# A change to a kernel

A Trainium2 kernel in raw Bass. Each change is traced through the code before it is run; then its result is given, and at the end why.

## The inputs

From the reference program:

~~~python
D_MODEL = 1024
BATCH = 1
SEQ = 1024
DEPTH = 1
N_HEADS_A = 16
N_KV_A = 2
HEAD_DIM_A = 64
GROUP_A = N_HEADS_A // N_KV_A
CMP_BLOCK = 32
CMP_STRIDE = 16
CMP_HIDDEN = 128
SEL_BLOCK = 64
SEL_TOPK = 16
WINDOW = 512
Q_BLOCK = 128
N_HEADS_R = 4
KEY_DIM_R = 128
VAL_DIM_R = 256
RET_CHUNK = 128
D_FF = ((8 * D_MODEL + 767) // 768) * 256
ROPE_THETA = 10000.0
EPS = 1e-6
NEG = -1e30
BIG = 1e9
W_Q_A = N_HEADS_A * HEAD_DIM_A
W_KV_A = 3 * 2 * N_KV_A * HEAD_DIM_A
W_G_A = 3 * N_HEADS_A
W_Q_R = N_HEADS_R * KEY_DIM_R
W_K_R = N_HEADS_R * KEY_DIM_R
W_V_R = N_HEADS_R * VAL_DIM_R
W_G_R = N_HEADS_R * VAL_DIM_R
W_MERGE = 2 * D_MODEL
IN_WIDTHS = (W_Q_A, W_KV_A, W_G_A, W_Q_R, W_K_R, W_V_R, W_G_R, W_MERGE)
IN_SPLITS = tuple(int(v) for v in np.cumsum(IN_WIDTHS)[:-1])
N_IN = sum(IN_WIDTHS)
kernel_name = "nsa_retention_gated_hybrid_block"
_drawn_inputs = setup_inputs
def setup_inputs(seed: int = 0) -> dict:
    key = jax.random.key(seed)
    ks = jax.random.split(key, 20)
    f32 = jnp.float32
    L = DEPTH
    nrm = lambda k, shape, s: jax.random.normal(k, shape, f32) * s
    gain = lambda k: 1.0 + 0.1 * jax.random.normal(k, (L, D_MODEL), f32)
    cmp_in = CMP_BLOCK * HEAD_DIM_A
    return {
        "x": jax.random.normal(ks[0], (BATCH, SEQ, D_MODEL), f32),
        "g_pre_mix": gain(ks[1]),
        "w_in": nrm(ks[2], (L, D_MODEL, N_IN), D_MODEL ** -0.5),
        "cmp_pos_k": nrm(ks[3], (L, CMP_BLOCK, HEAD_DIM_A), 0.1),
        "cmp_w1_k": nrm(ks[4], (L, cmp_in, CMP_HIDDEN), cmp_in ** -0.5),
        "cmp_w2_k": nrm(ks[5], (L, CMP_HIDDEN, HEAD_DIM_A), CMP_HIDDEN ** -0.5),
        "cmp_pos_v": nrm(ks[6], (L, CMP_BLOCK, HEAD_DIM_A), 0.1),
        "cmp_w1_v": nrm(ks[7], (L, cmp_in, CMP_HIDDEN), cmp_in ** -0.5),
        "cmp_w2_v": nrm(ks[8], (L, CMP_HIDDEN, HEAD_DIM_A), CMP_HIDDEN ** -0.5),
        "w_branch_a": nrm(ks[9], (L, N_HEADS_A * HEAD_DIM_A, D_MODEL), (N_HEADS_A * HEAD_DIM_A) ** -0.5),
        "w_branch_b": nrm(ks[10], (L, N_HEADS_R * VAL_DIM_R, D_MODEL), (N_HEADS_R * VAL_DIM_R) ** -0.5),
        "w_out": nrm(ks[11], (L, D_MODEL, D_MODEL), D_MODEL ** -0.5),
        "g_post_mix": gain(ks[12]),
        "g_pre_ffn": gain(ks[13]),
        "w_ffn_gate": nrm(ks[14], (L, D_MODEL, D_FF), D_MODEL ** -0.5),
        "w_ffn_up": nrm(ks[15], (L, D_MODEL, D_FF), D_MODEL ** -0.5),
        "w_ffn_down": nrm(ks[16], (L, D_FF, D_MODEL), D_FF ** -0.5),
        "g_post_ffn": gain(ks[17]),
    }
def setup_inputs(seed=0):
    import zlib
    import numpy as np
    out = dict(_drawn_inputs(seed))
    spreads = {}
    factors = {'cmp_pos_k': 8.0}
    for name, (base, spread) in spreads.items():
        noise = np.random.default_rng([zlib.crc32(name.encode()), seed]).standard_normal(out[name].shape)
        drawn = base * np.exp(spread * noise) if base else spread * noise
        out[name] = __import__('jax').numpy.asarray(drawn.astype(out[name].dtype))
    for name, factor in factors.items():
        out[name] = (out[name] * factor).astype(out[name].dtype)
    return out
~~~

## The kernel

This version passes the check below. Parts that the changes do not touch are left out, as marked.

~~~python
from contextlib import ExitStack
import concourse.bass as bass
from concourse import mybir
F32 = mybir.dt.float32
FR = mybir.dt.float32r
ALU = mybir.AluOpType
ACT = mybir.ActivationFunctionType
AX = mybir.AxisListType
P = 128
S = 1024
D = 1024
KC = D // P
SC = S // P
HALF = 512
DH = 64
KV = 2
NCMP = 64
RH = 4
DV = 256
# ... lines 20 to 23 left out
PAIRS = 8
# ... lines 25 to 27 left out
B_PAIR = B_Q0 + 1
B_WB = B_PAIR + 3 * PAIRS
# ... lines 30 to 33 left out
def groups_of(qi):
    sel = [("sel", kb, kb * P) for kb in range(qi + 1)]
# ... lines 36 to 38 left out
def layer(nc, x_d, wst_d, norm_d, rope_a_d, rope_r_d, ret_d, mask_d, w1_d, pos_d, w2k_d, w2v_d, out_d):
# ... lines 40 to 42 left out
    with ExitStack() as ctx:
        def sem(name):
            return ctx.enter_context(nc.semaphore(name))
        def tile(scope, name, shape, dt=F32):
            return scope.enter_context(nc.sbuf_tensor(name, [P, *shape], dt))
        XH = tile(ctx, "act_hi", [KC, S], FR)
        XL = tile(ctx, "act_lo", [KC, S], FR)
# ... lines 50 to 52 left out
        ident = tile(ctx, "ident", [P])
# ... lines 54 to 58 left out
        ps = ctx.enter_context(nc.psum_tensor("ps", [P, 8, HALF], F32))
# ... lines 60 to 84 left out
        R = tile(scr, "ret_state", [DV])
        Rh = tile(scr, "ret_state_hi", [2, DV], FR)
        Rl = tile(scr, "ret_state_lo", [2, DV], FR)
# ... lines 88 to 92 left out
        rrs = tile(scr, "ret_rstd", [SC])
        scr.close()
        sca = ExitStack()
# ... lines 96 to 102 stand in the diff
        kcl = tile(sca, "cmp_keys_lo", [KV, NCMP], FR)
        vch = tile(sca, "cmp_values_hi", [KV, DH], FR)
        vcl = tile(sca, "cmp_values_lo", [KV, DH], FR)
        gates = tile(sca, "gates", [SC, 48])
        qhi = tile(sca, "q_hi", [S], FR)
        qlo = tile(sca, "q_lo", [S], FR)
        maskr = tile(sca, "masks_r", [2 * P + SC * NCMP], FR)
        identr = tile(sca, "ident_r", [P], FR)
        scf = ExitStack()
        maskf = tile(scf, "masks_f32", [2 * P + SC * NCMP + 1])
        fraw = tile(scf, "kv_raw", [2, S])
        fswp = tile(scf, "kv_swapped", [S])
        kcs = tile(scf, "cmp_in_k", [KV, S + 16])
        vcs = tile(scf, "cmp_in_v", [KV, S + 16])
        w1 = tile(scf, "cmp_w1", [2, 16, P])
        w2k = tile(scf, "cmp_w2_k_twice", [P])
        w2v = tile(scf, "cmp_w2_v", [DH])
        pos = tile(scf, "cmp_pos", [2, 16])
        hb = tile(scf, "cmp_bias", [2])
# ... lines 122 to 143 stand in the diff
        ring2 = tile(scm, "loaded_rows", [2, S])
        mt = tile(scm, "merge_gate", [2, S])
        scm1 = ExitStack()
        YH = tile(scm1, "mix_hi", [KC, S], FR)
        YL = tile(scm1, "mix_lo", [KC, S], FR)
        tmp = tile(scm1, "branch_gated", [S])
        scm1.close()
        xn2 = tile(scm, "x_mid_normed", [2, D])
        sg = tile(scm, "silu_gate", [S])
        ff = tile(scm, "ffn_hidden", [S])
        FH = tile(scm, "ffn_hidden_hi", [2, S], FR)
        FL = tile(scm, "ffn_hidden_lo", [2, S], FR)
# ... lines 156 to 169 left out
        block = ctx.enter_context(nc.Block())
        def matmul3(out, wh_, wl_, xh_, xl_, first, last):
            nc.tensor.matmul(out, wh_, xh_, start=first, stop=False)
            nc.tensor.matmul(out, wh_, xl_, start=False, stop=False)
            return nc.tensor.matmul(out, wl_, xh_, start=False, stop=last)
        def t_job(pe, slot, n, xh, xl, bank, k_ready=None):
            pe.wait_ge(block_split, n)
            for k in range(KC):
# ... lines 178 to 180 left out
                for w, x in ((w_h, xh), (w_h, xl), (w_l, xh)):
                    for half in range(2):
                        mm = nc.tensor.matmul(ps[:, bank + half, :], w, x[:, k, half * HALF:(half + 1) * HALF],
                                              start=(k == 0 and w is w_h and x is xh),
                                              stop=(k == KC - 1 and w is w_l))
            mm.then_inc(blocks_multiplied, 1)
        s1_sq, s1_ms, s1_rms, s1_rstd = sem("s1_sq"), sem("s1_ms"), sem("s1_rms"), sem("s1_rstd")
        s1_xn, s1_tr, s1_hi, s1_lo = sem("s1_xn"), sem("s1_tr"), sem("s1_hi"), sem("s1_lo")
        def norm_T_act(act, hi, tr, hi_sem):
            for t in range(2 * SC):
                s, g = divmod(t, 2)
                act.wait_ge(tr, t + 1)
                nc.scalar.activation(hi[:, 4 * g:4 * g + 4, s * P:(s + 1) * P],
                                     ps[:, t % 4, :].rearrange("p (k n) -> p k n", k=4), ACT.Copy).then_inc(hi_sem, 1)
# ... lines 195 to 204 left out
        def norm_lo(dve, s, hi, lo, hi_sem, lo_sem):
            for g in range(2):
                t = 2 * s + g
                dve.wait_ge(hi_sem, t + 1)
                at = (slice(None), slice(4 * g, 4 * g + 4), slice(s * P, (s + 1) * P))
                nc.vector.tensor_tensor(lo[at], ps[:, t % 4, :].rearrange("p (k n) -> p k n", k=4),
                                        hi[at].bitcast(F32), ALU.subtract).then_inc(lo_sem, 1)
        def norm_T_pe(pe, rows, xn_sem, tr, lo_sem):
            for t in range(2 * SC):
# ... lines 214 to 217 left out
                for k in range(4):
                    mm = nc.tensor.transpose(ps[:, t % 4, k * P:(k + 1) * P],
# ... lines 220 to 373 left out
        def ret_dve(dve):
# ... lines 375 to 377 left out
            with dve.Fori(0, RH) as h:
# ... lines 379 to 440 left out
                for e in range(2):
                    for q in range(2):
                        dve.wait_ge(r_yt, h * 4 + (2 * e + q + 1))
                        at = slice(q * HALF, (q + 1) * HALF)
# ... lines 445 to 447 left out
        a_vcs, a_kcs, a_kk = sem("a_cmp_v_in"), sem("a_cmp_k_in"), sem("a_keys_placed")
        a_pad, a_mask = sem("a_pad"), sem("a_mask")
        a_hi, a_lo, a_vh, a_vl = sem("a_key_hi"), sem("a_key_lo"), sem("a_value_hi"), sem("a_value_lo")
# ... lines 451 to 457 left out
        def fixed_pe(pe):
# ... lines 459 to 463 left out
            for j in range(4):
                pe.wait_ge(block_split, B_KV + 5 + j)
                for k2 in range(2):
                    k = 2 * j + k2
                    for s in range(SC):
                        if k == 0 and s % 2 == 0:
                            pe.wait_ge(a_raw, s // 2 + 1)
                        at = slice(k2 * HALF, k2 * HALF + 304)
                        mm = matmul3(ps[:, bank_of(s), 0:304], XH[:, k, s * P:(s + 1) * P], XL[:, k, s * P:(s + 1) * P],
                                     wh[:, j % 2, at], wl[:, j % 2, at], k == 0, k == KC - 1)
                mm.then_inc(blocks_multiplied, 1)
# ... lines 475 to 478 left out
            for t, (src, ready) in enumerate(((kcs, a_kcs), (vcs, a_vcs))):
                pe.wait_ge(ready, 64)
                for jj in range(16):
                    mm = nc.tensor.matmul(ps[:, 4 + t, 0:P].rearrange("p (v n) -> p v n", v=KV), w1[:, t, jj, :],
                                          src[:, :, 2 * jj:2 * jj + 16 * (NCMP - 1) + 1:16],
                                          start=(jj == 0), stop=(jj == 15))
                mm.then_inc(a_mlp, 1)
                for jj in range(16):
                    mm = nc.tensor.matmul(ps[:, 6, t:t + 1], w1[:, t, jj, :], pos[:, t, jj:jj + 1],
                                          start=(jj == 0), stop=(jj == 15))
                mm.then_inc(a_mlp, 1)
# ... lines 490 to 494 left out
            for v in range(KV):
                mm = nc.tensor.matmul(ps[0:NCMP, 0, v * DH:(v + 1) * DH], hid[:, 1, v * NCMP:(v + 1) * NCMP], w2v[:],
                                      start=True, stop=True)
            mm.then_inc(a_cmp, 1)
# ... lines 499 to 502 left out
        def place_cmp(act, dst, src, done):
            for v in range(KV):
                act.dma_start(dst[0:64, v, 0:S], src[64 * v:64 * v + 64, :]).then_inc(done, 16)
                act.dma_start(dst[64:128, v, 0:S - 1], src[64 * v:64 * v + 64, 1:S]).then_inc(done, 16)
        def place_keys(act, br):
# ... lines 508 to 514 stand in the diff
            act.wait_ge(r_y_stored, 16 * (RH + 1))
            for dst, src in ((acos[:], rope_a_d[0]), (asin[:], rope_a_d[1]), (maskf[:], mask_d),
# ... lines 517 to 519 left out
            nc.scalar.activation(fraw[:, 0, :], two_banks(4), ACT.Copy).then_inc(a_raw, 1)
            act.wait_ge(a_raw, 1)
            swap32(act, fswp, fraw[:, 0, :], a_swp)
            act.wait_ge(blocks_multiplied, B_KV + 2)
            nc.scalar.activation(fraw[:, 1, :], two_banks(6), ACT.Copy).then_inc(a_raw, 1)
# ... lines 525 to 530 left out
            nc.scalar.activation(fraw[:, 0, :], two_banks(0), ACT.Copy).then_inc(a_raw, 1)
            act.wait_ge(a_raw, 3)
            swap32(act, fswp, fraw[:, 0, :], a_swp)
            act.wait_ge(blocks_multiplied, B_KV + 4)
            act.wait_ge(a_vcs, 64)
            nc.scalar.activation(fraw[:, 1, :], two_banks(2), ACT.Copy).then_inc(a_raw, 1)
            act.wait_ge(a_rope, 6)
            nc.scalar.activation(qhi[:], fraw[:, 0, :], ACT.Copy).then_inc(a_hi, 1)
            act.wait_ge(a_raw, 4)
            swap32(act, fswp, fraw[:, 1, :], a_swp)
            act.wait_ge(a_hi, 1)
# ... lines 542 to 548 stand in the diff
            place_keys(act, 1)
            act.wait_ge(blocks_multiplied, B_KV + 8)
            for g, b in ((0, 4), (1, 0)):
                nc.scalar.activation(Vh[:, 4 * g:4 * g + 4, :], ps[:, b:b + 4, 0:256], ACT.Copy).then_inc(a_vh, 1)
            for g, b in ((0, 4), (1, 0)):
                act.wait_ge(a_vl, g + 1)
                nc.scalar.activation(gates[:, 4 * g:4 * g + 4, :], ps[:, b:b + 4, 256:304], ACT.Sigmoid)\
                    .then_inc(a_gate, 1)
            for t in range(2):
                act.wait_ge(a_mlp, 4)
                nc.scalar.activation(hb[:, t:t + 1], ps[:, 6, t:t + 1], ACT.Copy).then_inc(a_hb, 1)
# ... lines 560 to 563 left out
            nc.scalar.activation(kch[:].rearrange("p v n -> p (v n)"), ps[:, 7, 0:P], ACT.Copy).then_inc(a_chi, 1)
# ... lines 565 to 567 left out
        def rope_dve(x, y, count):
            nc.vector.tensor_tensor(x, x, acos[:], ALU.mult).then_inc(a_rope, 1)
            nc.vector.tensor_tensor(y, y, asin[:], ALU.mult).then_inc(a_rope, 1)
            nc.vector.wait_ge(a_rope, count + 2)
            nc.vector.tensor_tensor(x, x, y, ALU.add).then_inc(a_rope, 1)
        def fixed_dve(dve):
# ... lines 574 to 580 left out
            nc.vector.tensor_copy(identr[:], ident[:]).then_inc(a_mask, 1)
            dve.wait_ge(a_swp, 64)
            rope_dve(fraw[:, 0, :], fswp[:], 0)
# ... lines 584 to 600 stand in the diff
                                    kch[:].rearrange("p v n -> p (v n)").bitcast(F32), ALU.subtract).then_inc(a_clo, 1)
            dve.wait_ge(a_chi, 2)
            nc.vector.tensor_tensor(vcl[0:NCMP].rearrange("p v n -> p (v n)"), ps[0:NCMP, 0, 0:P],
                                    vch[0:NCMP].rearrange("p v n -> p (v n)").bitcast(F32), ALU.subtract)\
                .then_inc(a_clo, 1)
            nc.vector.memset(Pw[:, :, 5 * P + NCMP:6 * P], 0.0).then_inc(a_pad, 1)
        UNITS = 2 * SC
        GROUPS = [groups_of(u // 2) for u in range(UNITS)]
        GOFF = [sum(len(g) for g in GROUPS[:u]) for u in range(UNITS + 1)]
# ... lines 610 to 622 stand in the diff
        att_s, att_mx, att_nm, att_exp = sem("att_scores"), sem("att_max"), sem("att_neg_max"), sem("att_exp")
        att_tr, att_hi, att_lo, att_pv = sem("att_turned"), sem("att_pt_hi"), sem("att_pt_lo"), sem("att_pv")
        att_c, att_og, att_y = sem("att_weights"), sem("att_gated_sem"), sem("att_y_rows")
        att_yt, att_yc, y_stored = sem("att_y_turned"), sem("att_y_copied"), sem("y_att_stored")
        def fill_pe(pe, base, done, slot0, m0, m1):
            for m in range(m0, m1):
                blk, half, r = m // 48, m // 24 % 2, m % 24
                k, pas = divmod(r, 3)
                slot = (slot0 + blk) % 2
                if r == 0:
                    if half == 0:
                        pe.wait_ge(block_split, base + (blk + 1))
                    pe.wait_ge(fill_out, done + (2 * blk + half))
                w = (wl if pas == 2 else wh)[:, slot, k * P:(k + 1) * P]
                x = (XL if pas == 1 else XH)[:, k, half * HALF:(half + 1) * HALF]
# ... lines 638 to 647 stand in the diff
                    nc.tensor.matmul(out[:, col:col + w], identr[:], m, start=False, stop=False)
# ... lines 649 to 662 stand in the diff
                a, b = (lo + 4 * g) * P, (lo + min(nb, 4 * g + 4)) * P
# ... lines 664 to 709 stand in the diff
            pe.wait_ge(block_split, B_Q0 + 1)
            for half in range(2):
                for k in range(KC):
                    if half == 1 and k == 0:
                        pe.wait_ge(fill_out, 1)
                    w_h, w_l = wh[:, 0, k * P:(k + 1) * P], wl[:, 0, k * P:(k + 1) * P]
                    at = slice(half * HALF, (half + 1) * HALF)
# ... lines 717 to 744 stand in the diff
            blk, half = divmod(j, 2)
            at = slice(half * HALF, (half + 1) * HALF)
            if half == 0:
                act.wait_ge(fill_half, n * 3 + (blk + 2))
            else:
                act.wait_ge(blocks_multiplied, n * 3 + (B_PAIR + blk + 1))
            if blk == 0:
# ... lines 752 to 757 stand in the diff
                nc.scalar.activation(fm[:], ps[:, F_BANK, :], ACT.Copy).then_inc(fill_out, 1)
                act.wait_ge(fill_out, n * 6 + (2 * blk + half + 3))
# ... lines 760 to 770 stand in the diff
            else:
                act.wait_ge(att_nm, n * 32 + (2 * u + 2))
# ... lines 773 to 798 stand in the diff
            nc.scalar.sem_inc(y_stored, 16)
            act.wait_ge(a_pad, 7)
            for half in range(2):
# ... lines 802 to 805 left out
                nc.scalar.activation(raw[:, half * HALF:(half + 1) * HALF], ps[:, F_BANK, :], ACT.Copy)\
                    .then_inc(fill_out, 1)
# ... lines 808 to 838 stand in the diff
                nc.vector.reduce_max(mx[:, p, 1:2], two_banks(0)[:, 0:(qi + 1) * P], AX.X).then_inc(att_mx, 1)
                dve.wait_ge(att_mx, n * 48 + (3 * u + 1))
                nc.vector.tensor_scalar(nm[:, p, 1:2], mx[:, p, 1:2], -ATT_SCALE, None, ALU.mult).then_inc(att_nm, 1)
            else:
                w = (min(qi, 4) + 1) * P
                dve.wait_ge(att_s, n * 32 + (2 * u + 2))
                nc.vector.reduce_max(mx[:, p, 2:3], two_banks(2)[:, 0:w], AX.X).then_inc(att_mx, 1)
                nc.vector.reduce_max(mx[:, p, 0:1], ps[:, 3, P:P + NCMP], AX.X).then_inc(att_mx, 1)
# ... lines 847 to 901 stand in the diff
            tt(qhi[:], raw[:], zero[:].to_broadcast([P, S]), ALU.add).then_inc(q_steps, 1)
            pool.wait_ge(q_steps, r * 4 + 4)
# ... lines 904 to 910 stand in the diff
                for kv in range(KV):
                    n = i * 2 + kv
                    for j in range(3):
                        if j == 2:
                            rope_pool(pool, n + 1)
                            pool.wait_ge(q_asm, n * 64 + 64)
                            rope_pool_split(pool, n + 1)
                        b = B_PAIR + 1 + 3 * kv + j
# ... lines 919 to 933 left out
        def merge_job(pe, slot, n, xh, xl, bank, ready):
            pe.wait_ge(block_split, n)
            for k in range(KC):
                pe.wait_ge(m_lo, ready + k + 1)
                w_h, w_l = wh[:, slot, k * P:(k + 1) * P], wl[:, slot, k * P:(k + 1) * P]
                for w, x in ((w_h, xh), (w_h, xl), (w_l, xh)):
                    for half in range(2):
                        mm = nc.tensor.matmul(ps[:, bank + half, :], w, x[:, k, half * HALF:(half + 1) * HALF],
                                              start=(k == 0 and w is w_h and x is xh),
                                              stop=(k == KC - 1 and w is w_l))
            mm.then_inc(blocks_multiplied, 1)
        def merge_act(act):
            act.wait_ge(q_asm, (PAIRS + 1) * 64)
            act.wait_ge(y_stored, (PAIRS + 1) * 16)
            act.wait_ge(m_stored, (4 * PAIRS + 1) * 16)
# ... lines 949 to 952 left out
            def split_y(k):
                act.wait_ge(m_ld[k % 2], 16 * (k // 2 + 1))
                dst = YH if k < KC else XH
                nc.scalar.activation(dst[:, k % KC, :], ring2[:, k % 2, :], ACT.Copy).then_inc(m_hi, 1)
# ... lines 957 to 1071 left out
        def ffn_gate_up_pe(pe, c, b, slot, first=False):
# ... lines 1073 to 1078 left out
        def ffn_down_pe(pe, c, odd, b, slot, first=False):
# ... lines 1080 to 1132 left out
        def ffn_add_dve(dve, c, down_block, t, first=False):
# ... lines 1134 to 1170 left out
        def _(sp):
# ... lines 1172 to 1183 left out
        def _(pool):
            nc.gpsimd.memset(zero[:], 0.0).then_inc(zero_set, 1)
            pool.wait_ge(zero_set, 1)
            def split(slot, b, loads, reused=True):
# ... lines 1188 to 1193 left out
                nc.gpsimd.tensor_tensor(wl[:, slot, :], wraw[:, slot, :], wh[:, slot, :].bitcast(F32),
                                        ALU.subtract).then_inc(block_split, 1)
# ... lines 1196 to 1201 left out
            first = B_WB + 1
# ... lines 1203 to 1207 left out
        def _(pe):
# ... lines 1209 to 1214 left out
        def _(act):
            act.dma_start(ident[:], norm_d[4, :, 0:P]).then_inc(consts_loaded, 16)
# ... lines 1217 to 1223 left out
        def _(dve):
# ... lines 1225 to 1229 left out
def kernel(**inputs):
# ... lines 1231 to 1237 left out
    wq, wkv, wg, wqr, wkr, wvr, wgr, wm = (w_in[:, e - w:e] for e, w in zip(ends, widths))
    def t_blocks(w):
        return list(w.reshape(KC, P, -1, P).transpose(2, 1, 0, 3).reshape(-1, P, 1024))
    def row_blocks(w, n):
        per = 1024 // n
        return list(w.reshape(KC // per, per, P, n).transpose(0, 2, 1, 3).reshape(-1, P, 1024))
# ... lines 1244 to 1250 stand in the diff
    for h in range(RH):
        blocks += row_blocks(wvr[:, h * DV:(h + 1) * DV], DV) + [qr[h], kr[h], gr[2 * h], gr[2 * h + 1]]
    blocks += [kv[0], kv[1], kv[2], kv[4]] + row_blocks(vsg, HALF)
    blocks.append(q[0])
    for n in range(PAIRS):
        blocks += [q[order[min(n + 1, PAIRS - 1)]], m[KC + n], m[n]]
    blocks += t_blocks(a["w_branch_b"][0])
    blocks += t_blocks(a["w_branch_a"][0].reshape(PAIRS, P, D)[order].reshape(D, D))
# ... lines 1259 to 1309 left out
    for name in arrays:
        arrays[name] = np.ascontiguousarray(arrays[name])
        args.append(nc.dram_tensor(name, arrays[name].shape, F32, kind="ExternalInput").ap())
    args.append(nc.dram_tensor("out", (S, D), F32, kind="ExternalOutput").ap())
# ... lines 1314 to 1316 left out
~~~

## The check

Each version is built for the chip and then run in the instruction-level simulator with its race detector on. The run must end, and the outputs must be finite and agree with the reference within bounds. A version can fail by a data race, a semaphore race, a deadlock, NaN or inf, wrong values, a read of memory that it has not written, or a refusal by the build. The simulator fills memory that was never written with NaN and refuses most reads of bytes that still belong to an earlier tile.

## Change 1, to the kernel above

~~~diff
--- before.py
+++ after.py
@@ -96,7 +96,7 @@
         acos = tile(sca, "att_cos", [S])
         asin = tile(sca, "att_sin", [S])
         kk = tile(sca, "keys_hi_twice", [2, KV, S], FR)
-        kl = tile(sca, "keys_lo", [2, KV, S], FR)
+        kl = tile(sca, "keys_lo", [2, S], FR)
         Vh = tile(sca, "values_hi", [SC, 2 * KV * DH], FR)
         Vl = tile(sca, "values_lo", [SC, 2 * KV * DH], FR)
         kch = tile(sca, "cmp_keys_hi", [KV, NCMP], FR)
@@ -122,22 +122,22 @@
         hid = fswp[:, 0:2 * P].rearrange("p (t n) -> p t n", t=2)
         scf.close()
         raw = tile(sca, "q_raw", [S])
-        swp = tile(sca, "q_swapped", [S])
-        qst = tile(sca, "q_hi_over_lo", [2, S], FR)
+        swp = qlo[:].bitcast(F32)
+        qst = tile(sca, "q_hi_over_lo", [2, 2, S], FR)
         Ps = tile(sca, "probs_sel", [2, S])
         Pw = tile(sca, "probs_win_cmp", [2, 6 * P])
-        PTh = tile(sca, "probs_T_hi", [2, HALF], FR)
-        PTl = tile(sca, "probs_T_lo", [2, HALF], FR)
+        PTh = tile(sca, "probs_T_hi", [3, HALF], FR)
+        PTl = tile(sca, "probs_T_lo", [3, HALF], FR)
         fm = tile(sca, "merge_half", [HALF])
         yT = tile(sca, "att_y_T", [S])
         yn = tile(sca, "att_y", [2, P])
-        og = tile(sca, "att_gated", [3, 2, DH])
+        og = tile(sca, "att_gated", [3, DH])
         mx = tile(sca, "row_max", [2, 3])
         nm = tile(sca, "neg_max", [2, 3])
-        ls = tile(sca, "row_sum", [2, 3, 2])
-        lm = tile(sca, "row_sum_held", [6])
-        li = tile(sca, "row_sum_inv", [6])
-        rg = tile(sca, "row_weight", [6])
+        ls = tile(sca, "row_sum", [2, 3])
+        lm = tile(sca, "row_sum_held", [2, 3])
+        li = tile(sca, "row_sum_inv", [2, 3])
+        rg = tile(sca, "row_weight", [2, 3])
         sca.close()
         scm = ExitStack()
         x2 = tile(scm, "x_mid", [SC, D])
@@ -508,7 +508,6 @@
             for v in range(KV):
                 for a in range(2):
                     act.dma_start(kk[64 * a:64 * a + 64, br, v, :].bitcast(F32), qhi[64 * v:64 * v + 64, :].bitcast(F32)).then_inc(a_kk, 16)
-                act.dma_start(kl[0:64, br, v, :].bitcast(F32), qlo[64 * v:64 * v + 64, :].bitcast(F32)).then_inc(a_kk, 16)
         def two_banks(b):
             return ps[:, b:b + 2, :].rearrange("p a n -> p (a n)")
         def fixed_act(act):
@@ -542,7 +541,7 @@
             act.wait_ge(a_lo, 1)
             place_keys(act, 0)
             act.wait_ge(a_rope, 9)
-            act.wait_ge(a_kk, 96)
+            act.wait_ge(a_kk, 64)
             nc.scalar.activation(qhi[:], fraw[:, 1, :], ACT.Copy).then_inc(a_hi, 1)
             act.wait_ge(a_hi, 2)
             act.wait_ge(a_lo, 2)
@@ -584,17 +583,17 @@
             dve.wait_ge(a_swp, 128)
             rope_dve(fraw[:, 0, :], fswp[:], 3)
             dve.wait_ge(a_hi, 1)
-            nc.vector.tensor_tensor(qlo[:], fraw[:, 0, :], qhi[:].bitcast(F32), ALU.subtract).then_inc(a_lo, 1)
+            nc.vector.tensor_tensor(kl[:, 0, :], fraw[:, 0, :], qhi[:].bitcast(F32), ALU.subtract).then_inc(a_lo, 1)
             dve.wait_ge(a_swp, 192)
             rope_dve(fraw[:, 1, :], fswp[:], 6)
             dve.wait_ge(a_hi, 2)
-            nc.vector.tensor_tensor(qlo[:], fraw[:, 1, :], qhi[:].bitcast(F32), ALU.subtract).then_inc(a_lo, 1)
+            nc.vector.tensor_tensor(kl[:, 1, :], fraw[:, 1, :], qhi[:].bitcast(F32), ALU.subtract).then_inc(a_lo, 1)
             for g, b in ((0, 4), (1, 0)):
                 dve.wait_ge(a_vh, g + 1)
                 nc.vector.tensor_tensor(Vl[:, 4 * g:4 * g + 4, :], ps[:, b:b + 4, 0:256],
                                         Vh[:, 4 * g:4 * g + 4, :].bitcast(F32), ALU.subtract).then_inc(a_vl, 1)
             dve.wait_ge(a_gate, 2)
-            first = gates[:, 0, :].rearrange("p (n b h) -> p n b h", b=3, h=2)[:, :, 0, :]
+            first = gates[:, 0, :].rearrange("p (m b) -> p m b", b=3)[:, :, 0]
             nc.vector.tensor_scalar(first, first, maskf[:, VALID:VALID + 1], None, ALU.mult).then_inc(a_gv, 1)
             dve.wait_ge(a_chi, 1)
             nc.vector.tensor_tensor(kcl[:].rearrange("p v n -> p (v n)"), ps[:, 7, 0:P],
@@ -610,13 +609,20 @@
         NG = GOFF[-1]
         FILL = 3 * 48
         BR = {"cmp": 0, "sel": 1, "win": 2}
-        TURNS = []
-        for u_ in range(UNITS):
-            TURNS += [("g", GOFF[u_] + g_) for g_ in range(len(GROUPS[u_]))]
-            if u_ >= 2 and u_ % 2 == 0:
-                TURNS.append(("y", u_ // 2 - 1))
-        TURNS.append(("y", SC - 1))
-        assert NG % 2 == 0 and len(TURNS) % 2 == 0
+        UNIT_OF = [u_ for u_ in range(UNITS) for _ in GROUPS[u_]]
+        WIN0 = [len([g_ for g_ in GROUPS[u_] if g_[0][0] == "sel"]) for u_ in range(UNITS)]
+        assert NG % 2 == 0
+        SHARE = [9 - 1.7 * len(g_) for gs in GROUPS for g_ in gs]
+        FILL_TO, FILL_AT = [], []
+        for s_ in range(NG):
+            last_ = FILL_TO[-1] if s_ else 0
+            want_ = int((FILL - 24) * sum(SHARE[:s_ + 1]) / sum(SHARE) + 0.5)
+            FILL_TO.append(min(want_, (last_ // 24 + 1) * 24))
+            if FILL_TO[-1] % 24 == 0 and FILL_TO[-1] > last_:
+                FILL_AT.append(s_)
+        assert len(FILL_AT) == 5 and FILL_AT[-1] < NG and FILL_TO[-1] == FILL - 24
+        GATED_AT = [GOFF[u_ + 1] + 2 for u_ in range(UNITS)]
+        Y_AT = [GOFF[2 * q_ + 2] + 4 for q_ in range(SC)]
         O_BANK, F_BANK, T_BANK = 6, 7, 4
         q_swp, q_steps, q_roped, q_asm = sem("q_swapped"), sem("q_rope_steps"), sem("q_roped"), sem("q_placed")
         fill_half, fill_out, m_stored = sem("fill_half"), sem("fill_out"), sem("merge_logits_stored")
@@ -638,10 +644,11 @@
                 mm = nc.tensor.matmul(ps[:, F_BANK, :], w, x, start=(r == 0), stop=(r == 23))
                 if r == 23:
                     mm.then_inc(blocks_multiplied if half else fill_half, 1)
-        def scores_pe(pe, n, kv, u):
-            qi, h = divmod(u, 2)
-            q2 = qst[:, h, qi * P:(qi + 1) * P]
-            q1 = qst[0:64, h, qi * P:(qi + 1) * P]
+        def scores_pe(pe, n, kv0, u, part):
+            kv, (qi, h) = (kv0 + u // UNITS) % KV, divmod(u % UNITS, 2)
+            q2 = qst[:, kv, h, qi * P:(qi + 1) * P]
+            own = slice(64 * kv, 64 * kv + 64)
+            q1 = qst[own, kv, h, qi * P:(qi + 1) * P]
             def block(out, k_hi, k_lo, masks):
                 nc.tensor.matmul(out, q2, k_hi, start=True, stop=False)
                 for col, w, m in masks:
@@ -649,14 +656,14 @@
                 return nc.tensor.matmul(out, q1, k_lo, start=False, stop=True)
             diag, edge = maskr[:, 0:P], maskr[:, P:2 * P]
             if u >= 1:
-                pe.wait_ge(att_exp, n * 48 + (3 * u - 2))
-            for g in range(qi // 4 + 1):
-                a, b = g * HALF, min((g + 1) * HALF, (qi + 1) * P)
-                mm = block(ps[:, g, 0:b - a], kk[:, 0, kv, a:b], kl[0:64, 0, kv, a:b],
-                           [(qi % 4 * P, P, diag)] if g == qi // 4 else [])
-            mm.then_inc(att_s, 1)
-            if u >= 1:
-                pe.wait_ge(att_exp, n * 48 + 3 * u)
+                pe.wait_ge(att_exp, n * 48 + (3 * u - 2 if part == 0 else 3 * u))
+            if part == 0:
+                for g in range(qi // 4 + 1):
+                    a, b = g * HALF, min((g + 1) * HALF, (qi + 1) * P)
+                    mm = block(ps[:, g, 0:b - a], kk[:, 0, kv, a:b], kl[own, 0, a:b],
+                               [(qi % 4 * P, P, diag)] if g == qi // 4 else [])
+                mm.then_inc(att_s, 1)
+                return
             lo = max(0, qi - 4)
             nb = qi - lo + 1
             for g in range((nb + 3) // 4):
@@ -664,46 +671,43 @@
                 masks = [(0, P, edge)] if qi >= 4 and g == 0 else []
                 if g == (nb - 1) // 4:
                     masks.append(((nb - 1) % 4 * P, P, diag))
-                block(ps[:, 2 + g, 0:b - a], kk[:, 1, kv, a:b], kl[0:64, 1, kv, a:b], masks)
-            block(ps[:, 3, P:P + NCMP], kch[:, kv, :], kcl[0:64, kv, :],
+                block(ps[:, 2 + g, 0:b - a], kk[:, 1, kv, a:b], kl[own, 1, a:b], masks)
+            block(ps[:, 3, P:P + NCMP], kch[:, kv, :], kcl[own, kv, :],
                   [(0, NCMP, maskr[:, CMPM + qi * NCMP:CMPM + (qi + 1) * NCMP])]).then_inc(att_s, 1)
-        def bank_free(pe, n, turn):
-            if turn >= 2:
-                kind, i = TURNS[turn - 2]
-                pe.wait_ge(att_lo if kind == "g" else att_yc, n * (NG if kind == "g" else SC) + (i + 1))
-        def turn_pe(pe, n, u, g):
-            turn = TURNS.index(("g", GOFF[u] + g))
-            group = GROUPS[u][g]
+        def turn_pe(pe, n, s):
+            u = UNIT_OF[s]
+            group = GROUPS[u][s - GOFF[u]]
             pe.wait_ge(att_exp, n * 48 + (3 * u + (1 if group[0][0] == "sel" else 3)))
-            bank_free(pe, n, turn)
+            if s >= 2:
+                pe.wait_ge(att_lo, n * NG + (s - 1))
             for j, (kind, _, col) in enumerate(group):
                 probs = Ps if kind == "sel" else Pw
-                mm = nc.tensor.transpose(ps[:, T_BANK + turn % 2, j * P:(j + 1) * P],
+                mm = nc.tensor.transpose(ps[:, T_BANK + s % 2, j * P:(j + 1) * P],
                                          probs[:, u % 2, col:col + P], ident[:])
             mm.then_inc(att_tr, 1)
-        def pv_pe(pe, n, kv, u, g):
+        def pv_pe(pe, n, kv, s):
+            u = UNIT_OF[s]
             qi, h = divmod(u, 2)
-            seq = GOFF[u] + g
-            if g == 0 and h == 0 and qi >= 1:
-                pe.wait_ge(att_og, n * SC + qi)
-            pe.wait_ge(att_lo, n * NG + (seq + 1))
+            if s == GOFF[u] and u >= 2:
+                pe.wait_ge(att_og, n * UNITS + (u - 1))
+            pe.wait_ge(att_lo, n * NG + (s + 1))
             last_kb = {"sel": qi, "win": qi, "cmp": None}
-            for j, (kind, kb, _) in enumerate(GROUPS[u][g]):
+            for j, (kind, kb, _) in enumerate(GROUPS[u][s - GOFF[u]]):
                 first = kind == "cmp" or kb == (0 if kind == "sel" else max(0, qi - 4))
-                out = ps[:, O_BANK, (BR[kind] * 2 + h) * DH:(BR[kind] * 2 + h + 1) * DH]
+                out = ps[:, O_BANK, (h * 3 + BR[kind]) * DH:(h * 3 + BR[kind] + 1) * DH]
                 if kind == "cmp":
                     v_h, v_l = vch[:, kv, :], vcl[:, kv, :]
                 else:
                     at = slice((BR[kind] - 1) * P + kv * DH, (BR[kind] - 1) * P + (kv + 1) * DH)
                     v_h, v_l = Vh[:, kb, at], Vl[:, kb, at]
-                mm = matmul3(out, PTh[:, seq % 2, j * P:(j + 1) * P], PTl[:, seq % 2, j * P:(j + 1) * P], v_h, v_l,
+                mm = matmul3(out, PTh[:, s % 3, j * P:(j + 1) * P], PTl[:, s % 3, j * P:(j + 1) * P], v_h, v_l,
                              first, kb == last_kb[kind])
             mm.then_inc(att_pv, 1)
         def y_pe(pe, n, qi):
-            turn = TURNS.index(("y", qi))
-            pe.wait_ge(att_y, n * SC + (qi + 1))
-            bank_free(pe, n, turn)
-            nc.tensor.transpose(ps[:, T_BANK + turn % 2, 0:P], yn[:, qi % 2, :], ident[:]).then_inc(att_yt, 1)
+            pe.wait_ge(att_y, n * UNITS + (2 * qi + 2))
+            if qi >= 1:
+                pe.wait_ge(att_yc, n * SC + qi)
+            nc.tensor.transpose(ps[:, O_BANK, 6 * DH:8 * DH], yn[:, qi % 2, :], ident[:]).then_inc(att_yt, 1)
         def att_pe(pe):
             fixed_pe(pe)
             pe.wait_ge(a_clo, 2)
@@ -717,28 +721,36 @@
                     mm = matmul3(ps[:, F_BANK, :], w_h, w_l, XH[:, k, at], XL[:, k, at], k == 0, k == KC - 1)
                 mm.then_inc(blocks_multiplied if half else fill_half, 1)
             pe.wait_ge(a_mask, 2)
-            pe.wait_ge(a_kk, 192)
+            pe.wait_ge(a_kk, 128)
+            pe.wait_ge(a_lo, 2)
             pe.wait_ge(a_pad, 7)
+            pe.wait_ge(q_asm, 64)
+            for part in range(2):
+                scores_pe(pe, 0, 0, 0, part)
             with pe.Fori(0, PAIRS // 2) as i:
                 for kv in range(KV):
                     n = i * 2 + kv
-                    pe.wait_ge(q_asm, n * 64 + 64)
-                    scores_pe(pe, n, kv, 0)
-                    filled = 0
-                    for u in range(UNITS):
-                        if u + 1 < UNITS:
-                            scores_pe(pe, n, kv, u + 1)
-                        ng = len(GROUPS[u])
-                        turn_pe(pe, n, u, 0)
-                        for g in range(ng):
-                            if g + 1 < ng:
-                                turn_pe(pe, n, u, g + 1)
-                            upto = FILL * (GOFF[u] + g + 1) // NG
-                            fill_pe(pe, n * 3 + B_PAIR, n * 6 + 2, (B_PAIR + 3 * kv) % 2, filled, upto)
-                            filled = upto
-                            pv_pe(pe, n, kv, u, g)
-                        if u >= 2 and u % 2 == 0:
-                            y_pe(pe, n, u // 2 - 1)
+                    def fill(m0, m1):
+                        fill_pe(pe, n * 3 + B_PAIR, n * 6 + 2, (B_PAIR + 3 * kv) % 2, m0, m1)
+                    for s in range(NG):
+                        u = UNIT_OF[s]
+                        g = s - GOFF[u]
+                        turn_pe(pe, n, s)
+                        if g == 0:
+                            if u == UNITS - 1:
+                                pe.wait_ge(q_asm, n * 64 + 128)
+                            scores_pe(pe, n, kv, u + 1, 0)
+                        if g == WIN0[u]:
+                            scores_pe(pe, n, kv, u + 1, 1)
+                        if s >= 2:
+                            pv_pe(pe, n, kv, s - 2)
+                        fill(FILL_TO[s - 1] if s else 0, FILL_TO[s])
+                        if s in Y_AT:
+                            y_pe(pe, n, Y_AT.index(s))
+                    pv_pe(pe, n, kv, NG - 2)
+                    fill(FILL - 24, FILL - 12)
+                    pv_pe(pe, n, kv, NG - 1)
+                    fill(FILL - 12, FILL)
                     y_pe(pe, n, SC - 1)
                     pe.wait_ge(att_yc, n * SC + SC)
         def fill_act(act, n, j):
@@ -752,6 +764,7 @@
                 nc.scalar.activation(raw[:, at], ps[:, F_BANK, :], ACT.Copy).then_inc(fill_out, 1)
                 if half == 1:
                     act.wait_ge(fill_out, n * 6 + 4)
+                    act.wait_ge(q_asm, n * 64 + 64)
                     swap32(act, swp, raw, q_swp)
             else:
                 act.wait_ge(m_stored, n * 64 + 16 * (2 * (blk - 1) + half + 1))
@@ -760,11 +773,11 @@
                 act.dma_start(ml_d[bass.ds(n + (KC if blk == 2 else 0), 1), :, at].rearrange("a p n -> p (a n)"),
                               fm[:]).then_inc(m_stored, 16)
         def exp_act(act, n, u, part):
-            qi, h = divmod(u, 2)
+            qi = u % UNITS // 2
             def exp(kind, out, src):
                 b = BR[kind]
                 nc.scalar.activation(out, src, ACT.Exp, bias=nm[:, u % 2, b:b + 1], scale=ATT_SCALE,
-                                     accum_out=ls[:, qi % 2, b, h:h + 1]).then_inc(att_exp, 1)
+                                     accum_out=ls[:, u % 2, b:b + 1]).then_inc(att_exp, 1)
             if part == 0:
                 act.wait_ge(att_nm, n * 32 + (2 * u + 1))
                 exp("sel", Ps[:, u % 2, 0:(qi + 1) * P], two_banks(0)[:, 0:(qi + 1) * P])
@@ -773,26 +786,24 @@
                 w = (min(qi, 4) + 1) * P
                 exp("win", Pw[:, u % 2, 0:w], two_banks(2)[:, 0:w])
                 exp("cmp", Pw[:, u % 2, 5 * P:5 * P + NCMP], ps[:, 3, P:P + NCMP])
-        def hi_act(act, n, u, g):
-            seq = GOFF[u] + g
-            turn = TURNS.index(("g", seq))
-            w = len(GROUPS[u][g]) * P
-            act.wait_ge(att_tr, n * NG + (seq + 1))
-            if seq >= 2:
-                act.wait_ge(att_pv, n * NG + (seq - 1))
-            nc.scalar.activation(PTh[:, seq % 2, 0:w], ps[:, T_BANK + turn % 2, 0:w], ACT.Copy).then_inc(att_hi, 1)
+        def hi_act(act, n, s):
+            u = UNIT_OF[s]
+            w = len(GROUPS[u][s - GOFF[u]]) * P
+            act.wait_ge(att_tr, n * NG + (s + 1))
+            if s >= 3:
+                act.wait_ge(att_pv, n * NG + (s - 2))
+            nc.scalar.activation(PTh[:, s % 3, 0:w], ps[:, T_BANK + s % 2, 0:w], ACT.Copy).then_inc(att_hi, 1)
         def y_act(act, n, qi):
-            turn = TURNS.index(("y", qi))
             act.wait_ge(att_yt, n * SC + (qi + 1))
             if qi == 0:
                 act.wait_ge(y_stored, n * 16 + 16)
-            nc.scalar.activation(yT[:, qi * P:(qi + 1) * P], ps[:, T_BANK + turn % 2, 0:P], ACT.Copy)\
+            nc.scalar.activation(yT[:, qi * P:(qi + 1) * P], ps[:, O_BANK, 6 * DH:8 * DH], ACT.Copy)\
                 .then_inc(att_yc, 1)
-        def place_q(act):
+        def place_q(act, turn):
             for h in range(2):
-                act.dma_start(qst[0:64, h, :].bitcast(F32), qhi[64 * h:64 * h + 64, :].bitcast(F32)).then_inc(q_asm, 16)
-                act.dma_start(qst[64:128, h, :].bitcast(F32), qlo[64 * h:64 * h + 64, :].bitcast(F32)).then_inc(q_asm, 16)
-        FILL_AT = [min(s_ for s_ in range(NG) if FILL * (s_ + 1) // NG >= 24 * (j + 1)) for j in range(6)]
+                for a, part in ((64 * turn, qhi), (64 - 64 * turn, qlo)):
+                    act.dma_start(qst[a:a + 64, turn, h, :].bitcast(F32),
+                                  part[64 * h:64 * h + 64, :].bitcast(F32)).then_inc(q_asm, 16)
         def att_act(act):
             fixed_act(act)
             nc.scalar.sem_inc(m_stored, 16)
@@ -808,31 +819,35 @@
             act.wait_ge(fill_out, 2)
             swap32(act, swp, raw, q_swp)
             act.wait_ge(q_roped, 1)
-            place_q(act)
+            place_q(act, 0)
+            for part in range(2):
+                exp_act(act, 0, 0, part)
             with act.Fori(0, PAIRS // 2) as i:
                 for kv in range(KV):
                     n = i * 2 + kv
-                    exp_act(act, n, 0, 0)
-                    exp_act(act, n, 0, 1)
-                    for u in range(UNITS):
-                        for g in range(max(2, len(GROUPS[u]))):
-                            if g < len(GROUPS[u]):
-                                hi_act(act, n, u, g)
-                            if g < 2 and u + 1 < UNITS:
-                                exp_act(act, n, u + 1, g)
-                            for j in range(6):
-                                at = FILL_AT[j] - GOFF[u]
-                                if 0 <= at < len(GROUPS[u]) and g == min(at + 1, len(GROUPS[u]) - 1):
-                                    fill_act(act, n, j)
-                        if u >= 2 and u % 2 == 0:
-                            y_act(act, n, u // 2 - 1)
+                    for s in range(NG):
+                        u = UNIT_OF[s]
+                        g = s - GOFF[u]
+                        if s - 1 in FILL_AT:
+                            fill_act(act, n, FILL_AT.index(s - 1))
+                        hi_act(act, n, s)
+                        if g == 0 and u >= 1 and len(GROUPS[u - 1]) - 1 == WIN0[u - 1]:
+                            exp_act(act, n, u, 1)
+                        if g == 1:
+                            exp_act(act, n, u + 1, 0)
+                        if g > WIN0[u] and g == len(GROUPS[u]) - 1:
+                            exp_act(act, n, u + 1, 1)
+                        if s - 1 in Y_AT:
+                            y_act(act, n, Y_AT.index(s - 1))
+                        if s == GOFF[UNITS - 4]:
+                            act.wait_ge(q_roped, n + 2)
+                            place_q(act, 1 - kv)
+                    fill_act(act, n, 5)
                     y_act(act, n, SC - 1)
                     act.wait_ge(att_yc, n * SC + SC)
                     act.dma_start(ya_d[bass.ds(n, 1)].rearrange("a p n -> p (a n)"), yT[:]).then_inc(y_stored, 16)
-                    act.wait_ge(q_roped, n + 2)
-                    place_q(act)
         def max_dve(dve, n, u, part):
-            qi = u // 2
+            qi = u % UNITS // 2
             p = u % 2
             if part == 0:
                 dve.wait_ge(att_s, n * 32 + (2 * u + 1))
@@ -847,55 +862,57 @@
                 dve.wait_ge(att_mx, n * 48 + (3 * u + 3))
                 nc.vector.tensor_scalar(nm[:, p, 0:3:2], mx[:, p, 0:3:2], -ATT_SCALE, None, ALU.mult)\
                     .then_inc(att_nm, 1)
-        def lo_dve(dve, n, u, g):
-            seq = GOFF[u] + g
-            turn = TURNS.index(("g", seq))
-            w = len(GROUPS[u][g]) * P
-            dve.wait_ge(att_hi, n * NG + (seq + 1))
-            nc.vector.tensor_tensor(PTl[:, seq % 2, 0:w], ps[:, T_BANK + turn % 2, 0:w],
-                                    PTh[:, seq % 2, 0:w].bitcast(F32), ALU.subtract).then_inc(att_lo, 1)
-        def combine_dve(dve, n, i, kv, qi):
-            dve.wait_ge(att_pv, n * NG + GOFF[2 * qi + 2])
-            nc.vector.tensor_scalar(lm[:], ls[:, qi % 2].rearrange("p b h -> p (b h)"), 1e-30, None, ALU.max)\
-                .then_inc(att_c, 1)
-            dve.wait_ge(att_c, n * 24 + (3 * qi + 1))
-            nc.vector.reciprocal(li[:], lm[:]).then_inc(att_c, 1)
-            dve.wait_ge(att_c, n * 24 + (3 * qi + 2))
-            nc.vector.tensor_tensor(rg[:], li[:], gates[:, qi, bass.ds(i * 12 + 6 * kv, 6)], ALU.mult)\
-                .then_inc(att_c, 1)
-            dve.wait_ge(att_c, n * 24 + (3 * qi + 3))
-            nc.vector.tensor_tensor(og[:].rearrange("p b h d -> p (b h) d"),
-                                    ps[:, O_BANK, 0:6 * DH].rearrange("p (c d) -> p c d", c=6),
-                                    rg[:].unsqueeze(2).to_broadcast([P, 6, DH]), ALU.mult).then_inc(att_og, 1)
-            dve.wait_ge(att_og, n * SC + (qi + 1))
-            nc.vector.tensor_reduce(yn[:, qi % 2, :], og[:].rearrange("p b h d -> p (h d) b"), AX.X, ALU.add)\
+        def lo_dve(dve, n, s):
+            u = UNIT_OF[s]
+            w = len(GROUPS[u][s - GOFF[u]]) * P
+            dve.wait_ge(att_hi, n * NG + (s + 1))
+            nc.vector.tensor_tensor(PTl[:, s % 3, 0:w], ps[:, T_BANK + s % 2, 0:w],
+                                    PTh[:, s % 3, 0:w].bitcast(F32), ALU.subtract).then_inc(att_lo, 1)
+        def weights_dve(dve, n, i, kv, u):
+            qi, h = divmod(u, 2)
+            dve.wait_ge(att_exp, n * 48 + (3 * u + 3))
+            nc.vector.tensor_scalar(lm[:, u % 2, :], ls[:, u % 2, :], 1e-30, None, ALU.max).then_inc(att_c, 1)
+            dve.wait_ge(att_c, n * 48 + (3 * u + 1))
+            nc.vector.reciprocal(li[:, u % 2, :], lm[:, u % 2, :]).then_inc(att_c, 1)
+            dve.wait_ge(att_c, n * 48 + (3 * u + 2))
+            nc.vector.tensor_tensor(rg[:, u % 2, :], li[:, u % 2, :],
+                                    gates[:, qi, bass.ds(i * 12 + (6 * kv + 3 * h), 3)], ALU.mult).then_inc(att_c, 1)
+        def gated_dve(dve, n, u):
+            qi, h = divmod(u, 2)
+            dve.wait_ge(att_pv, n * NG + GOFF[u + 1])
+            dve.wait_ge(att_c, n * 48 + (3 * u + 3))
+            nc.vector.tensor_tensor(og[:], ps[:, O_BANK, 3 * h * DH:3 * (h + 1) * DH].rearrange("p (c d) -> p c d", c=3),
+                                    rg[:, u % 2, :].unsqueeze(2).to_broadcast([P, 3, DH]), ALU.mult).then_inc(att_og, 1)
+            dve.wait_ge(att_og, n * UNITS + (u + 1))
+            nc.vector.tensor_reduce(yn[:, qi % 2, h * DH:(h + 1) * DH], og[:].rearrange("p b d -> p d b"), AX.X, ALU.add)\
                 .then_inc(att_y, 1)
         def att_dve(dve):
             fixed_dve(dve)
             dve.wait_ge(a_gv, 1)
+            for part in range(2):
+                max_dve(dve, 0, 0, part)
             with dve.Fori(0, PAIRS // 2) as i:
                 for kv in range(KV):
                     n = i * 2 + kv
-                    max_dve(dve, n, 0, 0)
-                    max_dve(dve, n, 0, 1)
-                    for u in range(UNITS):
-                        if u + 1 < UNITS:
+                    for s in range(NG):
+                        u = UNIT_OF[s]
+                        g = s - GOFF[u]
+                        lo_dve(dve, n, s)
+                        if g == 0:
                             max_dve(dve, n, u + 1, 0)
-                        if u >= 2 and u % 2 == 0:
-                            combine_dve(dve, n, i, kv, u // 2 - 1)
-                        for g in range(max(2, len(GROUPS[u]))):
-                            if g < len(GROUPS[u]):
-                                lo_dve(dve, n, u, g)
-                            if g == 0 and u + 1 < UNITS:
-                                max_dve(dve, n, u + 1, 1)
-                    combine_dve(dve, n, i, kv, SC - 1)
+                        if g == WIN0[u]:
+                            max_dve(dve, n, u + 1, 1)
+                            weights_dve(dve, n, i, kv, u)
+                        if s in GATED_AT:
+                            gated_dve(dve, n, GATED_AT.index(s))
+                    gated_dve(dve, n, UNITS - 1)
         def rope_pool(pool, r):
             tt = nc.gpsimd.tensor_tensor
             pool.wait_ge(q_swp, r * 64 + 64)
             tt(raw[:], raw[:], acos[:], ALU.mult).then_inc(q_steps, 1)
-            tt(swp[:], swp[:], asin[:], ALU.mult).then_inc(q_steps, 1)
+            tt(swp, swp, asin[:], ALU.mult).then_inc(q_steps, 1)
             pool.wait_ge(q_steps, r * 4 + 2)
-            tt(raw[:], raw[:], swp[:], ALU.add).then_inc(q_steps, 1)
+            tt(raw[:], raw[:], swp, ALU.add).then_inc(q_steps, 1)
             pool.wait_ge(q_steps, r * 4 + 3)
         def rope_pool_split(pool, r):
             tt = nc.gpsimd.tensor_tensor
@@ -904,7 +921,7 @@
             tt(qlo[:], raw[:], qhi[:].bitcast(F32), ALU.subtract).then_inc(q_roped, 1)
         def att_pool(pool, split):
             pool.wait_ge(att_consts_loaded, 7 * 16)
-            pool.wait_ge(a_kk, 192)
+            pool.wait_ge(a_kk, 128)
             rope_pool(pool, 0)
             rope_pool_split(pool, 0)
             with pool.Fori(0, PAIRS // 2) as i:
@@ -1244,7 +1261,7 @@
     q, kv = t_blocks(wq), t_blocks(wkv)
     qr, kr, gr, m = t_blocks(wqr), t_blocks(wkr), t_blocks(wgr), t_blocks(wm)
     order = [0, 4, 1, 5, 2, 6, 3, 7]
-    gate_w = wg.reshape(D, PAIRS, 2, 3)[:, order].transpose(0, 1, 3, 2).reshape(D, 48)
+    gate_w = wg.reshape(D, PAIRS, 2, 3)[:, order].reshape(D, 48)
     vsg = np.zeros((D, HALF), np.float32)
     vsg[:, 0:P], vsg[:, P:2 * P], vsg[:, 2 * P:2 * P + 48] = wkv[:, 3 * P:4 * P], wkv[:, 5 * P:6 * P], gate_w
     blocks = []
~~~

### Trace

1. Hunks in order.
- `kl` becomes `[2, S]`; `swp` becomes an F32 view of `qlo`; `qst` gains a turn axis; `PTh`/`PTl` get three slots; `og`, `ls`, `lm`, `li`, `rg` go per unit.
- `place_keys` loses the `kl` DMAs; `a_kk` waits 96→64, 192→128; VectorE writes `kl` directly; the gate layout becomes head-major.
- `TURNS` gives way to `FILL_TO`, `FILL_AT`, `GATED_AT`, `Y_AT`.
- `scores_pe` splits into parts and uses partitions `own`.
- `turn_pe` uses bank `4 + s % 2`; `pv_pe` uses columns `(h*3+BR)*DH` of bank 6; `y_pe` moves to bank 6, columns 384:512.
- The PE, ACT and DVE loops run over `s`, with a prologue for unit 0.
- `fill_act` gains a `q_asm` wait; `place_q` gains `turn`.
- `combine_dve` splits into `weights_dve` and `gated_dve`.
- Pool: `swp` view, `a_kk` 128. Host: gate order.

2. Counts and space. Each `place_keys` now issues 4 DMAs, 64 per call, matching 64 and 128. PE waits `a_lo >= 2` before reading `kl`. Per partition: `kl` −8 KiB, `swp` −4, `qst` +8, `PTh`/`PTl` +4, `og` −0.75. No growth.

3. Operands at `own`. For kv 1, `place_q(act, 1)` puts hi at 64:128 and lo at 0:64. `kk` holds hi on both halves, so `q2` is indifferent to order, and `q1 = qst[64:128]` is hi. `kl[64:128]` holds kv 1 because `fraw` carries v at `64*v`. Both operands start at partition 64, as TensorE's tile position rule requires. `kcl` is written on all 128 partitions from `ps[:, 7, 0:P]` with `w2k` "twice". The values line up.

4. The alias `swp`/`qlo`. Prologue: `swap32(act, swp, raw, q_swp)` writes `qlo` bytes; in the fixed phase `qlo` is no longer written or read in the printed lines. Pool reads after `q_swp`, then writes `qlo` after `q_steps >= r*4+4`. Can the next swap overwrite `qlo` while `place_q` reads it? The new `act.wait_ge(q_asm, n*64+64)` covers the placement for pair n. Placements are separated by waits at multiples of 64. The Trainium skill's page "DMA: Bandwidth & Descriptors" states that a float32r destination always casts; the view is F32 on the DMA, as with the other bitcast DMAs, so no cast arises. The body of `swap32` is left out.

5. Bank 6 now has three users: PE (PV and the y transpose), DVE (`gated_dve`), ACT (`y_act`). The Trainium skill's page "PSUM — Partial Sum Buffer" states that two engines on one bank and quadrant at once collide even at disjoint columns, reads against reads included. In the earlier version `combine_dve` read bank 6 only after both heads' PV (`att_pv >= GOFF[2*qi+2]`), and the next PE write waited `att_og >= n*SC + qi`, so the bank was exclusive.

6. New ordering of `gated_dve(u)`. It waits `att_pv >= n*NG + GOFF[u+1]`, the last PV group of unit u, then reads columns `3*h*DH:3*(h+1)*DH` over 128 partitions. Within the pair, the next PV write is `pv_pe(s = GOFF[u+1])`, unit u+1. Its waits:
`if s == GOFF[u] and u >= 2: pe.wait_ge(att_og, n * UNITS + (u - 1))` and `att_lo >= n*NG + s + 1`.
For unit u+1 the first is `att_og >= n*16 + u`, met by `gated_dve(u-1)`, not `gated_dve(u)`.

7. First trip, n = 0, u = 0. Let G = `GOFF[1]`. On DVE, `GATED_AT[0] = G + 2`, so the order is `lo_dve(G)`, `lo_dve(G+1)`, `lo_dve(G+2)`, then `gated_dve(0)` reading columns 0:192. On PE at step s = G+2: `turn_pe(G+2)`, possibly scores, then `pv_pe(G)`, unit 1, writing columns 192 upward of bank 6. Unit 1 fails `u >= 2`, so only `att_lo >= G+1` holds it, and that comes before `gated_dve(0)` in DVE order. In the other direction `gated_dve(0)` waits `att_pv >= G`, the PV of group G−1; through `lo_dve(G+2)` → `att_hi >= G+3` → `hi_act(G+2)` it knows `att_tr >= G+3` and `att_pv >= G`. The transpose `turn_pe(G+2)` precedes `pv_pe(G)` on PE. Can `max_dve` close it? A `max_dve` at step G+2 waits on scores issued at that same PE step, also ahead of `pv_pe(G)`. Nothing orders the PE write of unit 1 against the DVE read of unit 0.

8. The following group. `pv_pe(G+1)` at PE step G+3 waits `att_lo >= G+2`; `turn_pe(G+3)` waits `att_lo >= G+2`. Neither reaches past `lo_dve(G+2)`, so that write is unordered too unless it opens unit 2, where `att_og >= 1` holds it. Middle trip, u = 8: `pv_pe(GOFF[9])` waits `att_og >= 8`, from `gated_dve(7)`, while `gated_dve(8)` sits at DVE step `GOFF[9]+2`, the same step number as that PV. The overlap is built into every unit. The bytes are disjoint, the bank and all four quadrants are shared.

9. Accumulation bits. `groups_of` is partly left out. Within a unit the branch groups follow one another, and `start=True` clears bits only, so the finished columns of the other head keep their data. Does `y_pe` land inside an open group? `Y_AT[q] = GOFF[2q+2] + 4`; at that step `pv_pe(GOFF[2q+2]+2)` has just run. The transpose flags belong to the builder and are not printed. If the transpose clears bank 6's bits while a branch spans groups on both sides of it, the next PV matmul overwrites its partial sum. For qi = 5 or more, "sel" has six or more blocks over two groups of at most four, the first two of the unit; group index 2 is then "win", whose five blocks plus "cmp" continue in index 3. The transpose falls between index 2 and 3. That is a possible later fault, resting on unseen lines.

10. `y_act` reads bank 6, columns 384:512, after `att_yt`. PE continues with `turn_pe(s+1)` and `pv_pe(s-1)`, waiting only on `att_lo >= s`. `att_yc` is awaited only by the next `y_pe`. A second unordered pairing on bank 6, ACT read against PE write, follows from `Y_AT[0]` on.

11. Lookahead counts. The prologue supplies unit 0; each pair runs u+1 = 1..16, so `att_s` gains 32 and `att_exp` 48 per pair; unit 16 of pair n is unit 0 of pair n+1. The printed merge wait `(PAIRS+1)*64` equals one prologue placement plus 8. `gated_dve` runs for u = 0..14 in the loop if `GOFF[15]+2 < NG`, true with four groups in unit 15, and u = 15 after. `FILL_TO` ends at 120, five boundaries; the sixth half runs after the loop. ACT issues `exp_act(u+1, 1)` either at the last "win" group or at g = 0 of the next unit, once each. No cycle shows in the first steps: `exp_act(1,0)` at g = 1 needs scores from PE step 0.

12. Cross-pair reuse. `pv_pe` for units 0 and 1 skips `att_og`; `y_pe(SC-1)` waits `att_y >= n*16+16` and PE then waits `att_yc`, which covers the previous pair. `place_q(1-kv)` overwrites the slot last read by pair n−1's scores, long since followed by exps for which ACT waited on `att_nm`.

13. Weighing. Build, space and counts show no fault. The earliest fault is the pair of step 7: PE writing bank 6 for unit 1 while VectorE reads bank 6 for unit 0, unordered on every schedule, then repeated with `y_act`. The possible fault of step 9 comes later. The forecast is a PSUM bank conflict reported as a data race in the first pair.

Verdict before the run: it fails with a data race (chance of passing: 10 in 100).

### Result

The version failed with a data race.

~~~text
PsumBankConflict: PSUM bank conflict (core 0): DVE READ(ps) and the earlier PE WRITE(ps) both use PSUM bank 6, partitions 0-31, and nothing orders them: the earlier instruction is PE instruction #2639 and engine DVE is only synchronized with PE instructions through #2618.
Prior Instruction I-1696 :  PE Matmult out=[dt.float32@ps_set+3264:[[4096, 128], [1, 64]]] in=[dt.float32r@cmp_values_hi_set:[[128, 128], [1, 64]], dt.float32r@probs_T_lo_set+128:[[1536, 128], [1, 128]]] start_tensor_calc=False stop_tensor_calc=True tile_size=(128, 128) tile_position=(0, 0)  update:S[att_pv]++1
Current Instruction I-8302 : DVE TensorTensor wait:S[att_weights]>=R[DVE_tmp_8231] out=[dt.float32@att_gated_set:[[192, 128], [1, 192]]] in=[dt.float32@ps_set+3072:[[4096, 128], [1, 192]], dt.float32@row_weight_set:[[6, 128], [1, 3], [0, 64]]] op=AluOpType.mult  update:S[att_gated_sem]++1
~~~

## Trying a fix

Step 7 found it: PE's write at offset 3264, unit 1's first column in bank 6, has att_lo but no att_og from gated_dve(0), whose read starts at 3072. Steps 9 and 10 name the same bank's y hazards. Separately, FILL_AT ends at NG - 1, so ACT never calls fill_act(4).

~~~diff
--- before.py
+++ after.py
@@ -623,5 +623,5 @@
         assert len(FILL_AT) == 5 and FILL_AT[-1] < NG and FILL_TO[-1] == FILL - 24
         GATED_AT = [GOFF[u_ + 1] + 2 for u_ in range(UNITS)]
-        Y_AT = [GOFF[2 * q_ + 2] + 4 for q_ in range(SC)]
+        Y_AT = [GOFF[2 * q_ + 2] + 2 for q_ in range(SC)]
         O_BANK, F_BANK, T_BANK = 6, 7, 4
         q_swp, q_steps, q_roped, q_asm = sem("q_swapped"), sem("q_rope_steps"), sem("q_roped"), sem("q_placed")
@@ -689,6 +689,6 @@
             u = UNIT_OF[s]
             qi, h = divmod(u, 2)
-            if s == GOFF[u] and u >= 2:
-                pe.wait_ge(att_og, n * UNITS + (u - 1))
+            if s == GOFF[u] and u >= 1:
+                pe.wait_ge(att_og, n * UNITS + u)
             pe.wait_ge(att_lo, n * NG + (s + 1))
             last_kb = {"sel": qi, "win": qi, "cmp": None}
@@ -706,7 +706,6 @@
         def y_pe(pe, n, qi):
             pe.wait_ge(att_y, n * UNITS + (2 * qi + 2))
-            if qi >= 1:
-                pe.wait_ge(att_yc, n * SC + qi)
             nc.tensor.transpose(ps[:, O_BANK, 6 * DH:8 * DH], yn[:, qi % 2, :], ident[:]).then_inc(att_yt, 1)
+            pe.wait_ge(att_yc, n * SC + (qi + 1))
         def att_pe(pe):
             fixed_pe(pe)
@@ -743,9 +742,9 @@
                         if g == WIN0[u]:
                             scores_pe(pe, n, kv, u + 1, 1)
+                        if s in Y_AT:
+                            y_pe(pe, n, Y_AT.index(s))
                         if s >= 2:
                             pv_pe(pe, n, kv, s - 2)
                         fill(FILL_TO[s - 1] if s else 0, FILL_TO[s])
-                        if s in Y_AT:
-                            y_pe(pe, n, Y_AT.index(s))
                     pv_pe(pe, n, kv, NG - 2)
                     fill(FILL - 24, FILL - 12)
@@ -838,9 +837,11 @@
                         if g > WIN0[u] and g == len(GROUPS[u]) - 1:
                             exp_act(act, n, u + 1, 1)
-                        if s - 1 in Y_AT:
-                            y_act(act, n, Y_AT.index(s - 1))
+                        if s in Y_AT:
+                            y_act(act, n, Y_AT.index(s))
                         if s == GOFF[UNITS - 4]:
                             act.wait_ge(q_roped, n + 2)
                             place_q(act, 1 - kv)
+                    if NG - 1 in FILL_AT:
+                        fill_act(act, n, FILL_AT.index(NG - 1))
                     fill_act(act, n, 5)
                     y_act(act, n, SC - 1)
~~~

Each unit's first PV now waits for the previous unit's gated read. The y transpose and its ACT copy fall between units, before that PV, with no accumulation group open. At that step ACT and DVE need only work that PE has already issued, so no cycle is expected, and the missing fill call is restored. The main risk is a further fault in left-out lines, such as the buffer reuse waits around raw and swp. Chance of passing: 72 in 100.

The patched version passed the check.

The pass confirms the bank 6 cure; it was not run on a chip. PE gives up overlapping PV with the previous unit's gated read and with `y_act`. "Step 7 found it" misplaces the write: slot 0, j = 1 is likely step 8's `pv_pe(G+1)`. "Each unit's first PV" omits unit 0, held by `y_pe(SC - 1)`. The y and fill hunks had no run alone; "`FILL_AT` ends at NG - 1" leans on left-out `groups_of`. The assert `FILL_AT[-1] < NG` admits that end, and the patch serves it with the call after the loop.

## Why change 1 failed

The rule is in the message and in the Trainium skill's "PSUM — Partial Sum Buffer": two engines may not use one bank and quadrant at once, even at disjoint columns. Before the change `combine_dve` read after both heads, and the next write waited `att_og >= n * SC + qi`. On a chip an overlap raises a collision error and the reader mostly gets wrong data (not run).

The trace in hindsight. Steps 6 to 8 decided it; both writes, `pv_pe(G)` and `pv_pe(G+1)`, are unordered. Step 8's "built into every unit" is one unit too many: after `gated_dve(UNITS - 1)`, PE's next use of bank 6 is `y_pe(SC - 1)`, which waits on `att_y` for it.

Step 10 says "waiting only on `att_lo >= s`": `turn_pe` also waits on `att_exp`. That wait cannot cover `y_act`, which follows `hi_act(s+1)` on ACT, so the finding stands. Nor is `att_yc` awaited only by the next `y_pe`: PE also waits on it at the end of each pair, as step 12 has it.

The faults of steps 9 and 10 are not run. The patched version keeps y in bank 6, but puts it between units and holds PE on `att_yc`.

Step 11 counts five boundaries and a sixth half after the loop, but does not ask whether `s - 1` reaches the fifth. If that boundary is at NG − 1, as the likely group sizes give, it does not, and PE would wait for `fill_out` forever; no run showed this. Step 13's "counts show no fault" would then be false too.

Steps 9 and 11 guessed group sizes from the left-out `groups_of`; steps 3 and 4 leaned on left-out lines. The patched version keeps the `own` operands and the `swp` alias, which clears them in the simulator only.

To carry over. When a change lets two engines use one PSUM bank, reading or writing, even at different columns, check the waits by bank and quadrant, not by column. Run the wait's index for the first units and see which read it really covers.
